# A change to a kernel

A Trainium2 kernel in raw Bass. Each change is traced through the code before it is run; then its result is given, and at the end why.

## The inputs

From the reference program:

~~~python
D_MODEL = 1024
BATCH = 1
SEQ = 1024
DEPTH = 1
PLE_DIM = 256
BRANCH_WIDTH = D_MODEL // 2
HEAD_DIM = 128
RET_HEADS = BRANCH_WIDTH // HEAD_DIM
GDN_HEADS = BRANCH_WIDTH // HEAD_DIM
LRU_WIDTH = BRANCH_WIDTH
LRU_BLOCKS = 8
LRU_C = 8.0
CONV_WIDTH = 4
CHUNK = 64
N_BRANCHES = 3
ROPE_BASE = 10000.0
N_EXPERTS = 64
TOP_K = 8
N_GROUPS = 8
TOPK_GROUPS = 4
EXPERT_FF = 256
SHARED_FF = 256
ROUTED_SCALE = 2.5
MOE_BLOCK = 256
LN_EPS = 1e-5
DN_ALPHA = (2 * DEPTH) ** 0.25
DN_BETA = (8 * DEPTH) ** -0.25
IN_SPLITS = (BRANCH_WIDTH, BRANCH_WIDTH, BRANCH_WIDTH, BRANCH_WIDTH,
             3 * BRANCH_WIDTH, BRANCH_WIDTH, GDN_HEADS, GDN_HEADS,
             LRU_WIDTH, LRU_WIDTH,
             N_BRANCHES * D_MODEL)
D_IN = sum(IN_SPLITS)
kernel_name = 'hybrid_ret_gdn_rglru_moe_deepnorm'
~~~

The reference program's inputs, by name, type and shape:

~~~text
x: float32 [1, 1024, 1024]
p: float32 [1, 1, 1024, 256]
ln_in_g: float32 [1024]
ln_in_b: float32 [1024]
w_in: float32 [1, 1024, 8200]
b_in: float32 [1, 8200]
ret_norm_g: float32 [1, 512]
ret_norm_b: float32 [1, 512]
gdn_conv_w: float32 [1, 4, 1536]
gdn_a_log: float32 [1, 4]
gdn_dt_bias: float32 [1, 4]
gdn_norm_g: float32 [1, 128]
lru_conv_w: float32 [1, 4, 512]
lru_conv_b: float32 [1, 512]
lru_w_r: float32 [1, 8, 64, 64]
lru_b_r: float32 [1, 512]
lru_w_i: float32 [1, 8, 64, 64]
lru_b_i: float32 [1, 512]
lru_lambda: float32 [1, 512]
w_branch: float32 [1, 3, 512, 1024]
w_out: float32 [1, 1024, 1024]
ln1_g: float32 [1, 1024]
ln1_b: float32 [1, 1024]
router_w: float32 [1, 1024, 64]
router_b: float32 [1, 64]
exp_w_gu: float32 [1, 64, 1024, 512]
exp_w_down: float32 [1, 64, 256, 1024]
sh_w_gu: float32 [1, 1024, 512]
sh_w_down: float32 [1, 256, 1024]
ple_w_e: float32 [1, 256, 1024]
ple_w_g: float32 [1, 1024, 1024]
ple_b_g: float32 [1, 1024]
ln2_g: float32 [1, 1024]
ln2_b: float32 [1, 1024]
~~~

## The kernel

This version passes the check below. Parts that the changes do not touch are left out, as marked.

~~~python
import math
from contextlib import ExitStack
import numpy as np
import concourse.bass as bass
from concourse import mybir
F32 = mybir.dt.float32
I32 = mybir.dt.int32
ALU = mybir.AluOpType
ACT = mybir.ActivationFunctionType
AX = mybir.AxisListType
P = 128
SEQ = 1024
D = 1024
NT = SEQ // P
KD = D // P
W = 512
H = 4
CH = W // P
# ... lines 19 to 29 stand in the diff
GS = NE // NG
PLE = 256
LEVELS = 7
# ... lines 33 to 43 left out
COLS = {}
def _col_plan():
    at = 0
# ... lines 47 to 53 left out
CONSTS = {}
def rank_rows(r):
    for last, rows in ((2, 216), (4, 192), (8, 176), (16, 168), (24, 152), (32, 144), (36, 136)):
# ... lines 57 to 67 stand in the diff
N_CONSTS = _const_plan()
GAMMA = [1.0 - 2.0 ** (-5 - h) for h in range(H)]
def constant_table():
    out = np.zeros((P, N_CONSTS), np.float32)
    def put(name, a):
        at, n = CONSTS[name]
        out[:, at:at + n] = np.asarray(a, np.float32).reshape(P, n)
    i = np.arange(P)
    row, col = i[:, None], i[None, :]
# ... lines 77 to 92 left out
    put("rqdec", qdec)
    put("rkdec", np.exp(lg[None, :] * (P - 1.0 - row)) * scale)
    inv = np.float32(10000.0) ** (-np.linspace(0.0, 1.0, 64, dtype=np.float32))
# ... lines 96 to 103 stand in the diff
    def link(ins):
# ... lines 105 to 108 left out
ARENA = 53000
def build(nc, a, out):
    ctx = ExitStack()
    with ctx:
# ... lines 113 to 120 left out
            nc.all_engine_barrier()
# ... lines 122 to 128 stand in the diff
        top = [0]
        def carve(n, at=None):
            at0 = top[0] if at is None else at
            if at is None:
                top[0] += n
            assert at0 + n <= ARENA, (at0, n)
            return A[:, at0:at0 + n]
        cst = carve(N_CONSTS)
        cols = carve(N_COLS)
        def const(name):
            at, n = CONSTS[name]
            return cst[:, at:at + n]
# ... lines 141 to 143 left out
        ident = const("ident")
# ... lines 145 to 157 left out
        pads_in = nc.alloc_semaphore(name="pads_in")
# ... lines 159 to 164 left out
        O_W = ARENA - KD * D
# ... lines 166 to 173 left out
        def lay(start, end):
            at = [start]
            def take(n):
                at[0] += n
                assert at[0] <= end, (at[0], end)
                return A[:, at[0] - n:at[0]]
            return take
        def tok3(ap):
            return ap.rearrange("p (t c) -> p t c", t=NT)
        def row(name, lo, n):
            return a[name][lo:lo + n].rearrange("(a n) -> a n", a=1).broadcast_to([P, n])
# ... lines 185 to 201 left out
        take = lay(top[0], top[0] + CH * SEQ)
        yr = carve(CH * SEQ).rearrange("p (c s) -> p c s", c=CH)
        h = tok3(carve(NT * D, L_RAW))
        g_row, b_row = take(D), take(D)
# ... lines 206 to 212 stand in the diff
        qTs, kTs, qTd, sT, on, yt = (carve(W) for _ in range(6))
# ... lines 214 to 219 left out
        a_zero, a_pad = sem("a_zero"), sem("a_pad")
# ... lines 221 to 240 left out
        with nc.Block() as block:
            @block.sync
            def _(sp):
# ... lines 244 to 247 left out
                for i in range(2, 4):
# ... lines 249 to 262 stand in the diff
                    sp.wait_ge(r_grp, g - 1)
# ... lines 264 to 269 left out
            def _(pe):
# ... lines 271 to 370 left out
            def _(act):
                act.dma_start(ident, a["consts"][:, 0:P]).then_inc(a_id, 16)
                act.dma_start(g_row, row("ln_in_g", 0, D)).then_inc(a_gb, 16)
                act.dma_start(b_row, row("ln_in_b", 0, D)).then_inc(a_gb, 16)
                act.dma_start(cst[:, P:N_CONSTS], a["consts"][:, P:N_CONSTS]).then_inc(a_par, 16)
                act.dma_start(cols, a["cols"]).then_inc(a_par, 16)
                for i in range(2 * NT):
                    t, j = i // 2, i % 2
                    act.wait_ge(a_tp, i + 1)
# ... lines 380 to 386 stand in the diff
                    act.wait_ge(r_job, job + 1)
# ... lines 388 to 503 left out
            def _(pool):
                nc.gpsimd.memset(nhalf, -0.5).then_inc(a_rstd, 1)
                pool.wait_ge(a_rstd, 1)
# ... lines 507 to 512 stand in the diff
                    nc.gpsimd.tensor_scalar(rs, var, 1.0 / P, LN_EPS, ALU.mult, ALU.add).then_inc(r_rstd, 1)
# ... lines 514 to 750 left out
                def update(i):
                    s, t = i // NT, i % NT
                    pe.wait_ge(i_Pc, i - NT + 1)
                    pe.wait_ge(i_Tc, i - NT + 1)
                    if i >= NT + 2:
                        pe.wait_ge(i_X, i - NT - 1)
                    for hh in range(H):
                        if s < LEVELS - 1:
                            last = nc.tensor.matmul(hd(PS[:, 4 + i % 2, :], hh), hd(Xt[:, t, :], hh), hd(Pm[i % 2], hh),
                                                    start=True, stop=True)
                        else:
                            last = nc.tensor.matmul(hd(PS[:, 4 + i % 2, :], hh), hd(Pm[i % 2], hh), hd(Xt[:, t, :], hh),
                                                    start=True, stop=True)
                    last.then_inc(i_U, 1)
                def turn(i):
                    t = i % NT
                    if i < NT:
                        pe.wait_ge(p_X0, t + 1)
                        src = Xt
                    else:
                        pe.wait_ge(i_X, i - NT + 1)
                        src = X
                    if i >= 2:
                        pe.wait_ge(i_Tc, i - 1)
                    for hh in range(H):
                        last = nc.tensor.transpose(hd(PS[:, i % 2, :], hh), hd(src[:, t, :], hh), ident)
                    last.then_inc(i_T, 1)
# ... lines 778 to 1158 left out
        take = lay(M_W0 + M_SLOT, G_Y)
# ... lines 1160 to 1294 left out
        AC, R2 = after_mT, after_mT + NT * D
        R3, R3_END = O_W, ARENA - 540
        take = lay(R3_END, ARENA)
        pos_i = take(NT * TOPK).bitcast(I32)
        slot_i = take(NBLK).bitcast(I32)
# ... lines 1300 to 1303 left out
        take = lay(R2, R3)
# ... lines 1305 to 1312 left out
        E_GU = R2 + 3264
# ... lines 1314 to 1316 left out
        E_ROWS = E_GU + KD * 2 * FF + 2 * D
# ... lines 1318 to 1325 left out
        tot, off = (take(NT * NE) for _ in range(2))
        cnt, nblk, spill, one_e, cap_e, base_e = (take(NE) for _ in range(6))
        upto, eq_e, place = take(NE), take(NE), take(NE)
# ... lines 1329 to 1334 stand in the diff
        take = lay(R3, R3_END)
        hid = take(2 * SEQ).rearrange("p (f s) -> p f s", f=2)
        pt = take(NT * PLE).rearrange("p (t n) -> p t n", t=NT)
        pT = take(2 * SEQ).rearrange("p (f s) -> p f s", f=2)
        bg_row = take(D)
        pg = [carve(HALF, R3 + i * HALF) for i in range(2)]
        GU, DN = KD * 2 * FF, 2 * D
        NS = NE - 1
# ... lines 1343 to 1355 stand in the diff
        i_row, o_row = (take(2).bitcast(I32)[:, 0:1] for _ in range(2))
# ... lines 1357 to 1363 left out
        o_job, o_res, o_chain, o_stat, o_rstd, o_n, o_tp, o_hT, o_st = (sem("o_" + n) for n in (
            "job", "res", "chain", "stat", "rstd", "norm", "tp", "hT", "st"))
        e_par, e_lg, e_sc, e_chain, e_g, e_st, e_msk, e_tot, e_cnt, e_rank, e_cap, e_cols, e_rows, e_tab, e_pos = (
            sem("e_" + n) for n in ("par", "logits", "scores", "chain", "gates", "store", "mask", "totals", "count", "rank",
# ... lines 1368 to 1376 stand in the diff
            "gate", "xt", "xa", "xv", "g", "u", "sl", "hid", "dn", "ya", "yv", "out"))
        (s_w, s_idx, s_in, s_gate, s_xt, s_xe, s_gu, s_sl, s_hid, s_dn, s_y, s_out) = (sem("s_" + n) for n in (
# ... lines 1379 to 1392 stand in the diff
            return eng.value_load(spills[0:1, 0:1], min_val=1, max_val=OVB)
        def by_k(ap, n):
            return ap[:, 0:KD * n].rearrange("p (k n) -> p k n", k=KD)
        def by_f(ap, n):
            return ap[:, 0:2 * n].rearrange("p (f n) -> p f n", f=2)
        def bank4(b, n):
            return PS[:, b, 0:4 * n].rearrange("p (k n) -> p k n", k=4)
        def bank2(b, n):
            return PS[:, b, 0:2 * n].rearrange("p (f n) -> p f n", f=2)
        with nc.Block() as block:
            @block.sync
            def _(sp):
# ... lines 1405 to 1415 left out
                sp.dma_start(bg_row, row("ple_b_g", 0, D)).then_inc(f_bg, 16)
                wg_v = a["ple_w_g"].rearrange("(k p) n -> p k n", p=P)
# ... lines 1418 to 1429 stand in the diff
                        sp.wait_ge(f_dn, 2 * NT)
                    elif r == 1:
                        sp.wait_ge(f_pl, 2 * NT)
                    elif r < RING:
# ... lines 1434 to 1440 stand in the diff
                        sp.wait_ge(x_dn, chunks(r - RING + 1))
                    sp.dma_start(dn[r % RING], dn_v[bass.ds(e, 1)].rearrange("a p f n -> p (a f) n")).then_inc(x_wd[r % RING], 16)
# ... lines 1443 to 1446 left out
                slot_v = slot_d.rearrange("(b p) a -> b (p a)", p=P)
# ... lines 1448 to 1453 left out
                sp.wait_ge(x_u, NS - RING + 1)
                sp.dma_start(n_g, row("ln2_g", 0, D)).then_inc(n_par, 16)
                sp.dma_start(n_b, row("ln2_b", 0, D)).then_inc(n_par, 16)
                sp.wait_ge(x_u, NS - RING + 2)
                sp.wait_ge(x_dn, chunks(NS - RING + 2))
                n = n_spills(sp)
# ... lines 1460 to 1466 stand in the diff
                for i in range(4):
# ... lines 1468 to 1474 left out
            def _(pe):
# ... lines 1476 to 1570 left out
                for q in range(2 * NT):
# ... lines 1572 to 1581 left out
                    last.then_inc(f_pl, 1)
# ... lines 1583 to 1586 left out
                                                start=(f == 0), stop=(f == 1))
# ... lines 1588 to 1606 stand in the diff
                        for f in range(2):
                            last = nc.tensor.matmul(PS[0:n, bank + j, :], hid[:, f, lo:lo + n], weights[:, f, j * HALF:(j + 1) * HALF],
                                                    start=(f == 0), stop=(f == 1))
                    return last
                def down_two(weights, hid, n, bank):
                    for f in range(2):
                        for j in range(2):
                            last = nc.tensor.matmul(PS[64 * j:64 * j + n, bank, :], hid[:, f, P:P + n], weights[:, f, j * HALF:(j + 1) * HALF],
                                                    start=(f == 0), stop=(f == 1))
                    return last
                def down_four(weights, hid, n, bank):
                    for f in range(2):
                        for j in range(2):
                            at = 64 * j + 32 * f
# ... lines 1621 to 1657 stand in the diff
                        pe.wait_ge(x_ya, chunks(r - 1) + 1)
                        pe.wait_ge(x_yv, chunks(r - 1) + 1)
# ... lines 1660 to 1685 stand in the diff
                    pe.wait_ge(s_y, 2 * j + 2)
                    down(dn[RING - 1], by_f(hidT[1], P), 0, P, 6).then_inc(s_dn, 1)
            @block.scalar
            def _(act):
# ... lines 1690 to 1696 left out
                for q in range(4):
# ... lines 1698 to 1703 left out
                    nc.scalar.activation(up[q % 2], PS[:, 5 + 2 * (q % 2), :], ACT.Copy).then_inc(f_up, 1)
                for i in range(NT // 2):
                    act.wait_ge(f_tp, i + 1)
                    nc.scalar.activation(pT[:, :, 2 * i * P:(2 * i + 2) * P].rearrange("p f (t s) -> p t f s", t=2),
                                         PS[:, 4 + i % 2, :].rearrange("p (t f s) -> p t f s", t=2, f=2),
                                         ACT.Copy).then_inc(f_pT, 1)
# ... lines 1710 to 1717 stand in the diff
                        act.wait_ge(x_out, 16 * chunks(r - 1))
                    act.wait_ge(x_dn, c + 1)
                    last = nc.scalar.activation(out[r % 2][0:n, 0:HALF], PS[0:n, bank, :], ACT.Copy, scale=gate[r % 2][0:n, :])
                    if n <= 32:
# ... lines 1722 to 1750 stand in the diff
            @block.vector
            def _(v):
# ... lines 1753 to 1824 left out
                link(nc.vector.tensor_scalar(place[0:NE, :], const("ranks")[0:NE, :], rank_col, None, ALU.is_equal))
                link(nc.vector.tensor_tensor(eq_e[0:NE, :], place[0:NE, :], const("caps")[0:NE, :], ALU.mult))
# ... lines 1827 to 1860 left out
                for q in range(2 * NT):
                    t, j = q // 2, q % 2
                    v.wait_ge(f_dn, q + 1)
                    dst = acc[:, t, j * HALF:(j + 1) * HALF]
# ... lines 1865 to 1867 left out
                v.wait_ge(f_acc, 2 * NT)
                def ple_logits(q):
                    j = q // NT
                    v.wait_ge(f_pl, 2 * q + 1)
                    if q >= 2:
# ... lines 1873 to 1878 stand in the diff
                    v.wait_ge(f_pl, 2 * q + 2)
                    v.wait_ge(f_sg, q + 1)
                    link(nc.vector.tensor_tensor(pg[q % 2], pg[q % 2], PS[:, 4 + q % 2, :], ALU.mult))
                    dst = acc[:, t, j * HALF:(j + 1) * HALF]
                    nc.vector.tensor_tensor(dst, dst, pg[q % 2], ALU.add).then_inc(f_pr, 1)
                    if q + 1 < 2 * NT:
# ... lines 1885 to 1894 stand in the diff
                        v.wait_ge(x_out, 16 * chunks(r - 1))
                    v.wait_ge(x_gate, c + 1)
                    if n <= 32:
                        v.wait_ge(x_ya, c + 1)
                        for j in range(2):
                            dst = out[r % 2][0:n, j * HALF:(j + 1) * HALF]
                            last = nc.vector.scalar_tensor_tensor(dst, PS[64 * j + 32:64 * j + 32 + n, bank, :], g, dst,
                                                                  ALU.mult, ALU.add)
                        last.then_inc(x_yv, 1)
                        return
                    v.wait_ge(x_dn, c + 1)
                    src = PS[0:n, bank + 1, :] if n > 64 else PS[64:64 + n, bank, :]
                    nc.vector.tensor_scalar(out[r % 2][0:n, HALF:2 * HALF], src, g, None, ALU.mult).then_inc(x_yv, 1)
                def gates_in(r):
                    e = table(v, rank_e, r, NE - 1)
# ... lines 1910 to 1954 stand in the diff
                link = chained(v, n_chain)
# ... lines 1956 to 1963 left out
            def _(pool):
                for t in range(NT):
                    rstd_tile(pool, rstd, mv, t, o_stat, o_rstd, 0)
                for q in range(4):
                    half, f = q // 2, q % 2
                    hs = hid[:, f, half * HALF:(half + 1) * HALF]
# ... lines 1970 to 1976 stand in the diff
# ... lines 1977 to 1979 left out
# ... lines 1980 to 2027 stand in the diff
                    pool.wait_ge(s_idx, 2 * j + 2)
                    pool.wait_ge(s_xt, j + 1)
                    pool.wait_ge(s_gate, j + 1)
# ... lines 2031 to 2043 stand in the diff
# ... lines 2044 to 2047 left out
def lay_out(inputs):
# ... lines 2049 to 2052 left out
    def put(name, v):
        at, n = COLS[name]
        cols[:, at:at + n] = np.reshape(v, (n, P)).T
# ... lines 2056 to 2073 left out
    before = np.broadcast_to(np.arange(NG)[None, :] < np.arange(NG)[:, None], (NT, NG, NG))
# ... lines 2075 to 2091 left out
~~~

## The check

Each version is built for the chip and then run in the instruction-level simulator with its race detector on. The run must end, and the outputs must be finite and agree with the reference within bounds. A version can fail by a data race, a semaphore race, a deadlock, NaN or inf, wrong values, a read of memory that it has not written, or a refusal by the build. The simulator fills memory that was never written with NaN and refuses most reads of bytes that still belong to an earlier tile. The race detector takes semaphore waits and drains, with what follows from them, as order. Queue order serves between TensorE's matmuls and transposes, except in the row-tile case below; on another engine it does not order a compute instruction's write after an earlier compute instruction's read, whatever the distance. It also counts as data races, when nothing orders them, two engines on one PSUM bank and 32-partition quadrant, reads included; two matmuls from different row tiles of one tiling mode into one bank and quadrant; and two Pool instructions in which different Q7 cores both read or both write the same 16 partitions, the cores being counted from each operand's start partition. A wait on an engine's compute instruction covers its earlier compute instructions. Most reads of SBUF or PSUM bytes last written under another tensor's name are refused, padding included.

## Change 1, to the kernel above

~~~diff
--- before.py
+++ after.py
@@ -19,11 +19,12 @@
 HALF = 512
 NE = 64
 FF = 256
-HX = D + NE
 OVB = NE
 NBLK = 2 * NE + OVB
 RING = 5
-PADR = P
+PADR = 2 * P
+QD = D // 4
+QC = QD // 32
 SLOTS_AT = 9
 TOPK = 8
 NG = 8
@@ -57,11 +58,20 @@
         if r < last:
             return rows
     return P
+def place_order():
+    double = [r for r in range(NE - 1) if rank_rows(r) > P]
+    single = [r for r in range(NE - 1) if rank_rows(r) == P]
+    at = {r: (i + 0.5) / len(double) for i, r in enumerate(double)}
+    at.update({r: i / (len(single) - 1) for i, r in enumerate(single)})
+    return sorted(range(NE - 1), key=lambda r: (at[r], r)) + [NE - 1]
+PLACES = place_order()
+def place_rows(q):
+    return rank_rows(PLACES[q])
 def _const_plan():
     at = 0
     for name, n in (("ident", P), ("upper", P), ("level", LEVELS * P), ("rmask", H * P), ("rqdec", H * P),
                     ("rkdec", H), ("cos", NT * 64), ("sin", NT * 64),
-                    ("ranks", NE), ("caps", NE)):
+                    ("ranks", NE), ("caps", NE), ("quad", 1)):
         CONSTS[name] = (at, n)
         at += n
     return at
@@ -96,8 +106,9 @@
     ang = np.arange(SEQ, dtype=np.float32)[:, None] * inv[None, :].astype(np.float32)
     put("cos", np.cos(ang.astype(np.float32)).reshape(NT, P, 64).transpose(1, 0, 2))
     put("sin", np.sin(ang.astype(np.float32)).reshape(NT, P, 64).transpose(1, 0, 2))
-    put("ranks", np.broadcast_to(np.arange(NE), (P, NE)))
-    put("caps", np.broadcast_to([rank_rows(r) for r in range(NE)], (P, NE)))
+    put("ranks", np.broadcast_to(PLACES, (P, NE)))
+    put("caps", np.broadcast_to([place_rows(q) for q in range(NE)], (P, NE)))
+    put("quad", np.arange(P) // 32)
     return out
 def chained(eng, sem, start=0):
     n = [start]
@@ -122,7 +133,8 @@
         A = ctx.enter_context(nc.sbuf_tensor("arena", [P, ARENA], F32))
         PS = ctx.enter_context(nc.psum_tensor("banks", [P, 8, 512], F32))
         h_d = nc.dram_tensor("h_scratch", (P, NT, D), F32).ap()
-        hx_d = nc.dram_tensor("hx_scratch", (SEQ + PADR, HX), F32).ap()
+        hx_d = nc.dram_tensor("hx_scratch", (SEQ + PADR, D), F32).ap()
+        gt_d = nc.dram_tensor("gt_scratch", (SEQ + PADR, NE), F32).ap()
         acc_d = nc.dram_tensor("acc_scratch", (SEQ + PADR, D), F32).ap()
         slot_d = nc.dram_tensor("slot_scratch", (NBLK * P, 1), F32).ap()
         y_d = {n: nc.dram_tensor(f"y_{n}_scratch", (P, CH, SEQ), F32).ap() for n in ("ret", "lru")}
@@ -206,7 +218,7 @@
         st = take(NT * 12).rearrange("p (t j s) -> p t j s", t=NT, j=2)
         mv = take(NT * 2).rearrange("p (t s) -> p t s", t=NT)
         rstd = take(NT)
-        zero, pad_id = take(HX), take(P)
+        zero, pad_id = take(D), take(2 * P)
         ring = r_ring
         top[0] += 2 * KD * W + 3 * W
         qr, kr, kd, ta, tb = (carve(W) for _ in range(5))
@@ -249,14 +261,16 @@
                     sp.dma_start(h[:, 2 * i:2 * i + 2, :], xv[:, 2 * i:2 * i + 2, :]).then_inc(a_x[i], 16)
                 sp.dma_start(bias3, row("b_in", 0, 3 * W)).then_inc(r_par, 16)
                 sp.dma_start(ring[1], w_cols(R_GROUPS[1], W)).then_inc(r_w[1], 16)
-                sp.dma_start(pad_id, row("pad_id", 0, P)).then_inc(a_pad, 16)
+                for i in range(2):
+                    sp.dma_start(pad_id[:, i * P:(i + 1) * P], row("pad_id", 0, P)).then_inc(a_pad, 16)
                 sp.wait_ge(a_zero, 1)
-                sp.dma_start(hx_d[SEQ:SEQ + PADR, :], zero).then_inc(pads_in, 16)
-                sp.dma_start(acc_d[SEQ:SEQ + PADR, :], zero[:, 0:D]).then_inc(pads_in, 16)
-                sp.wait_ge(a_pad, 16)
-                slot_v = slot_d.rearrange("(b p) a -> b (p a)", p=P)
-                sp.dma_start(slot_v[0:P, :], pad_id).then_inc(pads_in, 16)
-                sp.dma_start(slot_v[P:NBLK, :], pad_id[0:OVB, :]).then_inc(pads_in, 16)
+                for i in range(2):
+                    pads = slice(SEQ + i * P, SEQ + (i + 1) * P)
+                    sp.dma_start(hx_d[pads, :], zero).then_inc(pads_in, 16)
+                    sp.dma_start(acc_d[pads, :], zero).then_inc(pads_in, 16)
+                    sp.dma_start(gt_d[pads, :], zero[:, 0:NE]).then_inc(pads_in, 16)
+                sp.wait_ge(a_zero, 2)
+                sp.dma_start(slot_d.rearrange("(b p) a -> b (p a)", p=2 * P), pad_id[0:NBLK // 2, :]).then_inc(pads_in, 16)
                 sp.wait_ge(a_h, NT)
                 sp.dma_start(h_d, h).then_inc(h_saved, 16)
                 for g in range(2, 6):
@@ -380,7 +394,7 @@
                     nc.scalar.activation(hT[:, 4 * j:4 * j + 4, t * P:(t + 1) * P],
                                          PS[:, 4 + i % 4, :].rearrange("p (c s) -> p c s", c=4), ACT.Copy).then_inc(a_hT, 1)
                 act.wait_ge(a_par, 32)
-                act.wait_ge(pads_in, 64)
+                act.wait_ge(pads_in, 112)
                 def lru_evacuate(job):
                     g, j = job // 8, job % 8
                     half = (j % 2) * HALF
@@ -507,6 +521,8 @@
                 for t in range(NT):
                     rstd_tile(pool, rstd, mv, t, a_stat, a_rstd, 1)
                 nc.gpsimd.memset(zero, 0.0).then_inc(a_zero, 1)
+                pool.wait_ge(a_pad, 32)
+                nc.gpsimd.tensor_scalar(pad_id[:, P:2 * P], pad_id[:, P:2 * P], float(P), None, ALU.add).then_inc(a_zero, 1)
                 var, rs = stat4[:, H:2 * H], stat4[:, 2 * H:3 * H]
                 for t in range(NT):
                     pool.wait_ge(r_var, t + 1)
@@ -1329,6 +1345,7 @@
         over = take(NT * NE)
         e_col = take(6)
         slot_f, spill_f = take(P), take(P)
+        slot_q = carve(4 * P, R2 + 2 * D + NT * 15)
         we = carve(2 * D, R2).rearrange("p (f n) -> p f n", f=2)
         up = [carve(HALF, R2 + i * HALF) for i in range(2)]
         wg = carve(KD * D, base).rearrange("p (j k n) -> p j k n", j=2, k=KD)
@@ -1343,13 +1360,18 @@
         gu = [carve(GU, at).rearrange("p (k n) -> p k n", k=KD) for at in (E_GU, base, base + GU, hT_at, hT_at + GU)]
         dn = [carve(DN, at).rearrange("p (f n) -> p f n", f=2) for at in [E_GU + GU] + [AC + i * DN for i in range(RING - 1)]]
         sl, hidT = ([carve(2 * rank_rows(0), R2 + (2 * n + i) * 2 * rank_rows(0)) for i in range(2)] for n in range(2))
-        xgA, xgB = ([carve(HX, E_ROWS + (2 * n + i) * HX) for i in range(2)] for n in range(2))
-        xg_spill = carve(HX, E_ROWS + 4 * HX)
-        yo_spill = carve(D, E_ROWS + 5 * HX)
-        assert 8 * rank_rows(0) <= 2 * D and E_ROWS + 5 * HX + D <= R3
-        xT = [carve(KD * rank_rows(0), R3 + 2048 + i * KD * rank_rows(0)) for i in range(2)]
+        rows_at = lay(E_ROWS, R3)
+        xgA = [rows_at(4 * QD) for _ in range(2)]
+        xgB = [rows_at(3 * QD) for _ in range(2)]
+        gtA, gtB = ([rows_at(NE) for _ in range(2)] for _ in range(2))
+        xg_spill, gt_spill, yo_spill = rows_at(D), rows_at(NE), rows_at(D)
+        quad_i = rows_at(4 * P).bitcast(I32)
+        X_SIZE = KD * 224
+        assert 8 * rank_rows(0) <= 2 * D and rank_rows(0) <= 224
+        xT = [carve(X_SIZE, R3 + 2048 + i * X_SIZE) for i in range(2)]
         yoA = [carve(D, at) for at in (R3, R2 + 2 * D)]
-        yoB = [carve(D, at) for at in (R3 + D, R3 + 2048 + 2 * KD * rank_rows(0))]
+        yoB = [carve(D, at) for at in (R3 + D, R3 + 2048 + 2 * X_SIZE)]
+        assert 2048 + 2 * X_SIZE + D <= 2 * SEQ + NT * PLE + 2 * SEQ + D
         take = lay(R3 + 2 * SEQ + NT * PLE + 2 * SEQ + D, R3_END)
         gateA, gateB = ([take(2)[:, 0:1] for _ in range(2)] for _ in range(2))
         gate_spill = take(2)[:, 0:1]
@@ -1368,9 +1390,9 @@
                                     "capacity", "cols", "rows", "tables", "pos"))
         e_slots = [sem(f"e_slots{i}") for i in range(2)]
         f_w, f_p, f_bg, f_wg, f_we = (sem("f_" + n) for n in ("w", "p", "bg", "wg", "we"))
-        f_gu, f_sl, f_up, f_hid, f_dn, f_acc, f_tp, f_pT, f_pl, f_lg, f_sg, f_pr, f_chain, f_st, f_sl2, f_stp, f_int = (
+        f_gu, f_sl, f_up, f_hid, f_dn, f_acc, f_tp, f_pT, f_pl, f_lg, f_sg, f_pr, f_chain, f_st, f_sl2, f_slq, f_stp, f_int = (
             sem("f_" + n) for n in ("gu", "sl", "up", "hid", "dn", "acc", "tp", "pT", "pl", "lg", "sg", "pr", "chain", "st",
-                                    "slots_in", "slots_t", "slots_int"))
+                                    "slots_in", "slots_quad", "slots_t", "slots_int"))
         x_wg, x_wd = ([sem(f"x_w{n}{i}") for i in range(RING)] for n in "gd")
         x_inA, x_inB = ([sem(f"x_in{n}{i}") for i in range(2)] for n in "AB")
         (x_gate, x_xt, x_xa, x_xv, x_g, x_u, x_sl, x_hid, x_dn, x_ya, x_yv, x_out) = (sem("x_" + n) for n in (
@@ -1379,14 +1401,24 @@
             "w", "idx", "in", "gate", "xt", "xe", "gu", "sl", "hid", "dn", "y", "out"))
         n_go, n_par, n_in = sem("n_go"), sem("n_par"), [sem(f"n_in{i}") for i in range(4)]
         n_chain, n_stat, n_rstd, n_out, n_st = (sem("n_" + n) for n in ("chain", "stat", "rstd", "out", "st"))
-        gu_v = a["exp_w_gu"].rearrange("e (k p) n -> e p k n", p=P)
+        gu_v = a["exp_w_gu"].rearrange("e (q c j) n -> e q j c n", q=4, c=QC)
+        gk_v = a["exp_w_gu"].rearrange("e (k p) n -> e p k n", p=P)
+        hq_d = hx_d.rearrange("s (q c) -> (s q) c", q=4)
         dn_v = a["exp_w_down"].rearrange("e (f p) n -> e p f n", p=P)
         def v4(ap):
             return ap.rearrange("p (t g e) -> p t g e", t=NT, g=NG)
         def more(r):
-            return rank_rows(r) - P
+            return place_rows(r) - P
+        def groups(r):
+            return -(-more(r) // 32)
+        def width(r):
+            return P + 32 * groups(r)
+        def landed(r, second):
+            return sum(16 * ((groups(q) if second else 4) + 1) for q in range(r % 2, r + 1, 2) if more(q) or not second)
         def chunks(r):
             return sum(2 if more(q) else 1 for q in range(r))
+        def pair(r):
+            return 2 * (r % 3)
         def table(eng, ap, i, most):
             return eng.value_load(ap[0:1, bass.ds(i, 1)], min_val=0, max_val=most)
         def n_spills(eng):
@@ -1418,12 +1450,16 @@
                 for j in range(2):
                     sp.dma_start(wg[:, j, :, :], wg_v[:, :, j * HALF:(j + 1) * HALF]).then_inc(f_wg, 16)
                 sp.wait_ge(o_n, NT)
-                sp.dma_start(hx_d[0:SEQ, 0:D].rearrange("(t p) d -> p t d", p=P), h).then_inc(o_st, 16)
+                sp.dma_start(hx_d[0:SEQ, :].rearrange("(t p) d -> p t d", p=P), h).then_inc(o_st, 16)
                 sp.wait_ge(e_g, 1)
-                sp.dma_start(hx_d[0:SEQ, D:HX].rearrange("(t p) e -> p t e", p=P),
+                sp.dma_start(gt_d[0:SEQ, :].rearrange("(t p) e -> p t e", p=P),
                              G.rearrange("p (t e) -> p t e", t=NT)).then_inc(e_st, 16)
                 sp.wait_ge(f_hid, 4)
                 sp.dma_start(we, a["ple_w_e"].rearrange("(f p) n -> p f n", p=P)).then_inc(f_we, 16)
+                def gate_up_in(dst, e, done):
+                    for q in range(4):
+                        sp.dma_start(dst[32 * q:32 * (q + 1), :, :],
+                                     gu_v[bass.ds(e, 1), q].rearrange("a j c n -> j (a c) n")).then_inc(done, 16)
                 def weights_in(r):
                     e = table(sp, rank_e, r, NE - 1)
                     if r == 0:
@@ -1434,7 +1470,7 @@
                         sp.wait_ge(f_pl, 4 * NT)
                     else:
                         sp.wait_ge(x_u, r - RING + 1)
-                    sp.dma_start(gu[r % RING], gu_v[bass.ds(e, 1)].rearrange("a p k n -> p (a k) n")).then_inc(x_wg[r % RING], 16)
+                    gate_up_in(gu[r % RING], e, x_wg[r % RING])
                     if 0 < r < RING:
                         sp.wait_ge(f_st, 16)
                     elif r:
@@ -1460,7 +1496,7 @@
                 with sp.Fori(0, n) as j:
                     e = table(sp, spill_e, j, NE - 1)
                     sp.wait_ge(s_dn, j + 1)
-                    sp.dma_start(gu[RING - 1], gu_v[bass.ds(e, 1)].rearrange("a p k n -> p (a k) n")).then_inc(s_w, 16)
+                    sp.dma_start(gu[RING - 1], gk_v[bass.ds(e, 1)].rearrange("a p k n -> p (a k) n")).then_inc(s_w, 16)
                     sp.dma_start(dn[RING - 1], dn_v[bass.ds(e, 1)].rearrange("a p f n -> p (a f) n")).then_inc(s_w, 16)
                 sp.wait_ge(n_go, 1)
                 av = acc_d[0:SEQ, :].rearrange("(t p) d -> p t d", p=P)
@@ -1588,19 +1624,19 @@
                     last.then_inc(f_pl, 1)
                     if q == SLOTS_AT:
                         pe.wait_ge(f_sl2, 32)
+                        pe.wait_ge(f_slq, 1)
                         nc.tensor.transpose(PS[:, 0, 0:P], slot_f, ident)
-                        nc.tensor.transpose(PS[:, 0, P:NBLK], spill_f[0:OVB, :], ident[0:OVB, 0:OVB]).then_inc(f_stp, 1)
-                def transposes(rows, n):
-                    for k in range(KD):
-                        last = nc.tensor.transpose(PS[:, k // 4, (k % 4) * n:(k % 4 + 1) * n], rows[0:n, k * P:(k + 1) * P],
-                                                   ident[0:n, 0:n])
-                    return last
+                        nc.tensor.transpose(PS[:, 0, P:NBLK], spill_f[0:OVB, :], ident[0:OVB, 0:OVB])
+                        for g in range(4):
+                            last = nc.tensor.matmul(PS[:, 1, g * P:(g + 1) * P],
+                                                    slot_q[:, g * P:(g + 1) * P], ident, start=True, stop=True)
+                        last.then_inc(f_stp, 1)
                 def gate_up(weights, x, n, bank, part):
                     for f in range(2):
                         for k in range(KD):
                             last = nc.tensor.matmul(PS[:, bank + part, f * n:(f + 1) * n],
                                                     weights[:, k, part * FF + f * P:part * FF + (f + 1) * P],
-                                                    by_k(x, n)[:, k, :], start=(k == 0), stop=(k == KD - 1))
+                                                    x[:, k, 0:n], start=(k == 0), stop=(k == KD - 1))
                     return last
                 def down(weights, hid, lo, n, bank):
                     for j in range(2):
@@ -1621,37 +1657,26 @@
                             last = nc.tensor.matmul(PS[at:at + n, bank, :], hid[:, f, P:P + n], weights[:, f, j * HALF:(j + 1) * HALF],
                                                     start=True, stop=True, tile_position=(0, at))
                     return last
-                def rows_in(r):
-                    c = chunks(r)
-                    pe.wait_ge(x_inA[r % 2], 16 * (r // 2) + 16)
-                    if c:
-                        pe.wait_ge(x_xa, c)
-                        pe.wait_ge(x_xv, c)
-                    else:
-                        pe.wait_ge(f_int, 1)
-                    transposes(xgA[r % 2], P).then_inc(x_xt, 1)
-                def more_rows_in(r):
-                    c = chunks(r)
-                    pe.wait_ge(x_inB[r % 2], 16 * (r // 2) + 16)
-                    pe.wait_ge(x_xa, c + 1)
-                    pe.wait_ge(x_xv, c + 1)
-                    transposes(xgB[r % 2], more(r)).then_inc(x_xt, 1)
+                def hidden(r):
+                    n = place_rows(r)
+                    pe.wait_ge(x_wg[r % RING], 64 * (r // RING) + 64)
+                    pe.wait_ge(x_xt, chunks(r + 1))
+                    if r >= 3:
+                        pe.wait_ge(x_hid, r - 2)
+                        pe.wait_ge(x_ya, chunks(r - 2))
+                        pe.wait_ge(x_yv, chunks(r - 2))
+                    x = by_k(xT[r % 2], width(r))
+                    gate_up(gu[r % RING], x, n, pair(r), 0).then_inc(x_g, 1)
+                    gate_up(gu[r % RING], x, n, pair(r), 1).then_inc(x_u, 1)
                 pe.sem_inc(s_dn, 1)
-                rows_in(0)
-                more_rows_in(0)
+                pe.wait_ge(f_int, 1)
+                hidden(0)
                 for r in range(NS):
-                    n, c = rank_rows(r), chunks(r)
-                    pe.wait_ge(x_wg[r % RING], 16 * (r // RING) + 16)
-                    pe.wait_ge(x_xa, chunks(r + 1))
-                    pe.wait_ge(x_xv, chunks(r + 1))
-                    if r >= 2:
-                        pe.wait_ge(x_hid, r - 1)
-                        pe.wait_ge(x_ya, chunks(r - 1))
-                        pe.wait_ge(x_yv, chunks(r - 1))
-                    gate_up(gu[r % RING], xT[r % 2], n, 2 + 2 * (r % 2), 0).then_inc(x_g, 1)
-                    gate_up(gu[r % RING], xT[r % 2], n, 2 + 2 * (r % 2), 1).then_inc(x_u, 1)
+                    n = place_rows(r)
+                    if r == 1:
+                        pe.wait_ge(f_pr, 2 * NT)
                     if r + 1 < NS:
-                        rows_in(r + 1)
+                        hidden(r + 1)
                     pe.wait_ge(x_hid, r + 1)
                     pe.wait_ge(x_wd[r % RING], 16 * (r // RING) + 16)
                     if r:
@@ -1660,26 +1685,28 @@
                     else:
                         pe.wait_ge(f_pr, 2 * NT)
                     down(dn[r % RING], by_f(hidT[r % 2], n), 0, P, 6).then_inc(x_dn, 1)
-                    if r + 1 < NS and more(r + 1):
-                        more_rows_in(r + 1)
-                    own = 2 + 2 * (r % 2)
                     if more(r) > 64:
-                        down(dn[r % RING], by_f(hidT[r % 2], n), P, more(r), own).then_inc(x_dn, 1)
+                        down(dn[r % RING], by_f(hidT[r % 2], n), P, more(r), pair(r)).then_inc(x_dn, 1)
                     elif more(r) > 32:
-                        down_two(dn[r % RING], by_f(hidT[r % 2], n), more(r), own).then_inc(x_dn, 1)
+                        down_two(dn[r % RING], by_f(hidT[r % 2], n), more(r), pair(r)).then_inc(x_dn, 1)
                     elif more(r):
-                        down_four(dn[r % RING], by_f(hidT[r % 2], n), more(r), own).then_inc(x_dn, 1)
+                        down_four(dn[r % RING], by_f(hidT[r % 2], n), more(r), pair(r)).then_inc(x_dn, 1)
                 n = n_spills(pe)
                 with pe.Fori(0, n) as j:
-                    pe.wait_ge(s_in, 16 * j + 16)
-                    pe.wait_ge(x_xa, chunks(NS))
-                    pe.wait_ge(x_xv, chunks(NS))
-                    transposes(xg_spill, P).then_inc(s_xt, 1)
+                    pe.wait_ge(s_in, 32 * j + 32)
+                    pe.wait_ge(x_hid, NS - 2)
+                    pe.wait_ge(x_ya, chunks(NS - 2))
+                    pe.wait_ge(x_yv, chunks(NS - 2))
+                    for k in range(KD):
+                        last = nc.tensor.transpose(PS[:, k // 4, (k % 4) * P:(k % 4 + 1) * P], xg_spill[:, k * P:(k + 1) * P], ident)
+                    last.then_inc(s_xt, 1)
                     pe.wait_ge(s_w, 32 * j + 32)
                     pe.wait_ge(s_xe, 2 * j + 2)
                     pe.wait_ge(x_hid, NS - 1)
-                    gate_up(gu[RING - 1], xT[1], P, 4, 0)
-                    gate_up(gu[RING - 1], xT[1], P, 4, 1).then_inc(s_gu, 1)
+                    pe.wait_ge(x_ya, chunks(NS - 1))
+                    pe.wait_ge(x_yv, chunks(NS - 1))
+                    gate_up(gu[RING - 1], by_k(xT[1], P), P, 2, 0)
+                    gate_up(gu[RING - 1], by_k(xT[1], P), P, 2, 1).then_inc(s_gu, 1)
                     pe.wait_ge(s_hid, j + 1)
                     pe.wait_ge(x_ya, chunks(NS))
                     pe.wait_ge(x_yv, chunks(NS))
@@ -1710,8 +1737,6 @@
                 for q in range(2 * NT):
                     act.wait_ge(f_lg, q + 1)
                     nc.scalar.activation(pg[q % 2], pg[q % 2], ACT.Sigmoid).then_inc(f_sg, 1)
-                def x_half(r, lo, n):
-                    nc.scalar.activation(by_k(xT[r % 2], rank_rows(r))[:, 0:4, lo:lo + n], bank4(0, n), ACT.Copy).then_inc(x_xa, 1)
                 def y_half(r, out, gate, n, c, bank):
                     act.wait_ge(x_gate, c + 1)
                     if r >= 2:
@@ -1722,29 +1747,25 @@
                         last = nc.scalar.activation(out[r % 2][0:n, HALF:2 * HALF], PS[64:64 + n, bank, :], ACT.Copy,
                                                     scale=gate[r % 2][0:n, :])
                     last.then_inc(x_ya, 1)
-                act.wait_ge(x_xt, 1)
-                x_half(0, 0, P)
-                act.wait_ge(x_xt, 2)
-                x_half(0, P, more(0))
+                def outputs(r):
+                    y_half(r, yoA, gateA, P, chunks(r), 6)
+                    if more(r):
+                        y_half(r, yoB, gateB, more(r), chunks(r) + 1, pair(r))
                 for r in range(NS):
-                    n, c, c1 = rank_rows(r), chunks(r), chunks(r + 1)
+                    n = place_rows(r)
                     act.wait_ge(x_g, r + 1)
-                    nc.scalar.activation(by_f(sl[r % 2], n), bank2(2 + 2 * (r % 2), n), ACT.Silu).then_inc(x_sl, 1)
-                    if r + 1 < NS:
-                        act.wait_ge(x_xt, c1 + 1)
-                        x_half(r + 1, 0, P)
-                    y_half(r, yoA, gateA, P, c, 6)
-                    if r + 1 < NS and more(r + 1):
-                        act.wait_ge(x_xt, c1 + 2)
-                        x_half(r + 1, P, more(r + 1))
-                    if more(r):
-                        y_half(r, yoB, gateB, more(r), c + 1, 2 + 2 * (r % 2))
+                    if r >= 2:
+                        act.wait_ge(x_hid, r - 1)
+                    nc.scalar.activation(by_f(sl[r % 2], n), bank2(pair(r), n), ACT.Silu).then_inc(x_sl, 1)
+                    if r:
+                        outputs(r - 1)
+                outputs(NS - 1)
                 n = n_spills(act)
                 with act.Fori(0, n) as j:
                     act.wait_ge(s_xt, j + 1)
                     nc.scalar.activation(by_k(xT[1], P)[:, 0:4, :], bank4(0, P), ACT.Copy).then_inc(s_xe, 1)
                     act.wait_ge(s_gu, j + 1)
-                    nc.scalar.activation(by_f(sl[1], P), bank2(4, P), ACT.Silu).then_inc(s_sl, 1)
+                    nc.scalar.activation(by_f(sl[1], P), bank2(2, P), ACT.Silu).then_inc(s_sl, 1)
                     act.wait_ge(s_gate, j + 1)
                     act.wait_ge(s_dn, j + 2)
                     nc.scalar.activation(yo_spill[:, 0:HALF], PS[:, 6, :], ACT.Copy, scale=gate_spill).then_inc(s_y, 1)
@@ -1873,6 +1894,18 @@
                         v.wait_ge(f_pr, q - 1)
                     nc.vector.tensor_tensor(pg[q % 2], PS[:, 6 + q % 2, :], bg_row[:, j * HALF:(j + 1) * HALF],
                                             ALU.add).then_inc(f_lg, 1)
+                def turn(rows, r, lo, n):
+                    x = by_k(xT[r % 2], width(r))[:, :, lo:lo + 32 * n].rearrange("p c (g i) -> p g c i", i=32)
+                    src = rows[r % 2][:, 0:n * QD].rearrange("p (g c j) -> p g c j", g=n, j=32)
+                    nc.vector.transpose(x, src).then_inc(x_xt, 1)
+                def rows_in(r):
+                    if r >= 2:
+                        v.wait_ge(x_u, r - 1)
+                    v.wait_ge(x_inA[r % 2], landed(r, False))
+                    turn(xgA, r, 0, 4)
+                    if more(r):
+                        v.wait_ge(x_inB[r % 2], landed(r, True))
+                        turn(xgB, r, P, groups(r))
                 ple_logits(0)
                 for q in range(2 * NT):
                     j, t = q // NT, q % NT
@@ -1885,10 +1918,11 @@
                         ple_logits(q + 1)
                     if q == SLOTS_AT:
                         v.wait_ge(f_stp, 1)
+                        nc.vector.tensor_scalar(quad_i, PS[:, 1, :], 4.0, const("quad"), ALU.mult, ALU.add)
                         nc.vector.tensor_copy(slot_i, PS[:, 0, 0:NBLK]).then_inc(f_int, 1)
+                    if q == 2 * NT - 2:
+                        rows_in(0)
                 v.sem_inc(s_y, 2)
-                def x_half(r, lo, n):
-                    nc.vector.tensor_copy(by_k(xT[r % 2], rank_rows(r))[:, 4:8, lo:lo + n], bank4(1, n)).then_inc(x_xv, 1)
                 def y_half(r, out, gate, n, c, bank):
                     g = gate[r % 2][0:n, :]
                     if r >= 2:
@@ -1910,45 +1944,44 @@
                     if r >= 2:
                         v.wait_ge(x_ya, chunks(r - 1))
                         v.wait_ge(x_yv, chunks(r - 1))
-                    v.wait_ge(x_inA[r % 2], 16 * (r // 2) + 16)
-                    nc.vector.tensor_scalar(gateA[r % 2], xgA[r % 2][:, bass.ds(e + D, 1)], 1.0, None, ALU.mult).then_inc(x_gate, 1)
+                    v.wait_ge(x_inA[r % 2], landed(r, False))
+                    nc.vector.tensor_scalar(gateA[r % 2], gtA[r % 2][:, bass.ds(e, 1)], 1.0, None, ALU.mult).then_inc(x_gate, 1)
                     if more(r):
-                        v.wait_ge(x_inB[r % 2], 16 * (r // 2) + 16)
-                        nc.vector.tensor_scalar(gateB[r % 2][0:more(r), :], xgB[r % 2][0:more(r), bass.ds(e + D, 1)], 1.0, None,
+                        v.wait_ge(x_inB[r % 2], landed(r, True))
+                        nc.vector.tensor_scalar(gateB[r % 2][0:more(r), :], gtB[r % 2][0:more(r), bass.ds(e, 1)], 1.0, None,
                                                 ALU.mult).then_inc(x_gate, 1)
+                def outputs(r):
+                    y_half(r, yoA, gateA, P, chunks(r), 6)
+                    if more(r):
+                        y_half(r, yoB, gateB, more(r), chunks(r) + 1, pair(r))
                 v.wait_ge(e_tab, 2)
                 gates_in(0)
-                v.wait_ge(x_xt, 1)
-                x_half(0, 0, P)
-                v.wait_ge(x_xt, 2)
-                x_half(0, P, more(0))
+                v.wait_ge(f_pl, 4 * NT)
                 for r in range(NS):
-                    n, c, c1 = rank_rows(r), chunks(r), chunks(r + 1)
+                    n = place_rows(r)
+                    if r + 1 < NS:
+                        rows_in(r + 1)
+                        gates_in(r + 1)
                     v.wait_ge(x_sl, r + 1)
                     v.wait_ge(x_u, r + 1)
-                    nc.vector.tensor_tensor(by_f(hidT[r % 2], n), by_f(sl[r % 2], n), bank2(3 + 2 * (r % 2), n),
+                    if r >= 2:
+                        v.wait_ge(x_dn, chunks(r - 1))
+                    nc.vector.tensor_tensor(by_f(hidT[r % 2], n), by_f(sl[r % 2], n), bank2(pair(r) + 1, n),
                                             ALU.mult).then_inc(x_hid, 1)
-                    if r + 1 < NS:
-                        v.wait_ge(x_xt, c1 + 1)
-                        x_half(r + 1, 0, P)
-                        gates_in(r + 1)
-                    y_half(r, yoA, gateA, P, c, 6)
-                    if r + 1 < NS and more(r + 1):
-                        v.wait_ge(x_xt, c1 + 2)
-                        x_half(r + 1, P, more(r + 1))
-                    if more(r):
-                        y_half(r, yoB, gateB, more(r), c + 1, 2 + 2 * (r % 2))
+                    if r:
+                        outputs(r - 1)
+                outputs(NS - 1)
                 n = n_spills(v)
                 with v.Fori(0, n) as j:
                     e = table(v, spill_e, j, NE - 1)
-                    v.wait_ge(s_in, 16 * j + 16)
+                    v.wait_ge(s_in, 32 * j + 32)
                     v.wait_ge(s_y, 2 * j + 2)
-                    nc.vector.tensor_scalar(gate_spill, xg_spill[:, bass.ds(e + D, 1)], 1.0, None, ALU.mult).then_inc(s_gate, 1)
+                    nc.vector.tensor_scalar(gate_spill, gt_spill[:, bass.ds(e, 1)], 1.0, None, ALU.mult).then_inc(s_gate, 1)
                     v.wait_ge(s_xt, j + 1)
                     nc.vector.tensor_copy(by_k(xT[1], P)[:, 4:8, :], bank4(1, P)).then_inc(s_xe, 1)
                     v.wait_ge(s_sl, j + 1)
                     v.wait_ge(s_gu, j + 1)
-                    nc.vector.tensor_tensor(by_f(hidT[1], P), by_f(sl[1], P), bank2(5, P), ALU.mult).then_inc(s_hid, 1)
+                    nc.vector.tensor_tensor(by_f(hidT[1], P), by_f(sl[1], P), bank2(3, P), ALU.mult).then_inc(s_hid, 1)
                     v.wait_ge(s_gate, j + 1)
                     v.wait_ge(s_dn, j + 2)
                     nc.vector.tensor_scalar(yo_spill[:, HALF:2 * HALF], PS[:, 7, :], gate_spill, None, ALU.mult).then_inc(s_y, 1)
@@ -1970,7 +2003,7 @@
                     pool.wait_ge(f_sl, q + 1)
                     pool.wait_ge(f_up, q + 1)
                     nc.gpsimd.tensor_tensor(hs, hs, up[q % 2], ALU.mult).then_inc(f_hid, 1)
-                pool.wait_ge(pads_in, 64)
+                pool.wait_ge(pads_in, 112)
                 pool.wait_ge(e_pos, 1)
                 for t in range(NT):
                     for k in range(TOPK):
@@ -1980,48 +2013,59 @@
                         nc.gpsimd.indirect_dma_start(
                             out=slot_d, out_offset=bass.IndirectOffsetOnAxis(ap=pos_i[:, i:i + 1], axis=0),
                             in_=tok_id[:, t:t + 1], in_offset=None).then_inc(e_slots[i % 2], 16)
-                def gather(rows, block, n, done):
+                def gather(rows, table, at, n, done):
                     nc.gpsimd.indirect_dma_start(
-                        out=rows[0:n, :], out_offset=None, in_=hx_d,
-                        in_offset=bass.IndirectOffsetOnAxis(ap=slot_i[0:n, block:block + 1], axis=0)).then_inc(done, 16)
+                        out=rows[0:n, :], out_offset=None, in_=table,
+                        in_offset=bass.IndirectOffsetOnAxis(ap=at, axis=0)).then_inc(done, 16)
+                def gather_place(r):
+                    block, i = 2 * PLACES[r], r % 2
+                    for g in range(4):
+                        gather(xgA[i][:, g * QD:(g + 1) * QD], hq_d, quad_i[:, g * P + block:g * P + block + 1], P, x_inA[i])
+                    gather(gtA[i], gt_d, slot_i[:, block:block + 1], P, x_inA[i])
+                    if more(r):
+                        for g in range(groups(r)):
+                            gather(xgB[i][:, g * QD:(g + 1) * QD], hq_d, quad_i[:, g * P + block + 1:g * P + block + 2], P, x_inB[i])
+                        gather(gtB[i], gt_d, slot_i[0:more(r), block + 1:block + 2], more(r), x_inB[i])
                 def add_rows(rows, block, n):
                     nc.gpsimd.indirect_dma_start(
                         out=acc_d, out_offset=bass.IndirectOffsetOnAxis(ap=slot_i[0:n, block:block + 1], axis=0),
                         in_=rows[0:n, :], in_offset=None, compute_op=ALU.add).then_inc(x_out, 16)
-                pool.wait_ge(o_st, 16)
-                pool.wait_ge(e_st, 16)
-                pool.wait_ge(f_int, 1)
-                gather(xgA[0], 0, P, x_inA[0])
-                gather(xgB[0], 1, more(0), x_inB[0])
-                gather(xgA[1], 2, P, x_inA[1])
-                gather(xgB[1], 3, more(1), x_inB[1])
-                for r in range(NS):
-                    q = r + 2
-                    if q < NS:
-                        pool.wait_ge(x_xt, chunks(r + 1))
-                        pool.wait_ge(x_gate, chunks(r + 1))
-                        gather(xgA[r % 2], 2 * q, P, x_inA[r % 2])
-                        if more(q):
-                            gather(xgB[r % 2], 2 * q + 1, more(q), x_inB[r % 2])
-                    elif q == NS:
-                        gather(xg_spill, 2 * NS, P, s_in)
-                    c = chunks(r)
+                def add_place(r):
+                    c, block = chunks(r), 2 * PLACES[r]
                     if c:
                         pool.wait_ge(x_out, 16 * c)
                     else:
                         pool.wait_ge(f_st, 16)
                     pool.wait_ge(x_ya, c + 1)
                     pool.wait_ge(x_yv, c + 1)
-                    add_rows(yoA[r % 2], 2 * r, P)
+                    add_rows(yoA[r % 2], block, P)
                     if more(r):
-                        pool.wait_ge(x_out, 16 * c + 16)
                         pool.wait_ge(x_ya, c + 2)
                         pool.wait_ge(x_yv, c + 2)
-                        add_rows(yoB[r % 2], 2 * r + 1, more(r))
+                        add_rows(yoB[r % 2], block + 1, more(r))
+                pool.wait_ge(f_sl2, 32)
+                nc.gpsimd.tensor_copy(slot_q.rearrange("p (g q i) -> p g q i", g=4, q=4),
+                                      slot_f.rearrange("p (g i) -> p g i", g=4).unsqueeze(2).broadcast_to([P, 4, 4, 32])).then_inc(f_slq, 1)
+                pool.wait_ge(o_st, 16)
+                pool.wait_ge(e_st, 16)
+                pool.wait_ge(f_int, 1)
+                gather_place(0)
+                gather_place(1)
+                for r in range(2, NS + 3):
+                    if r < NS:
+                        pool.wait_ge(x_xt, chunks(r - 1))
+                        pool.wait_ge(x_gate, chunks(r - 1))
+                        gather_place(r)
+                    elif r == NS:
+                        gather(xg_spill, hx_d, slot_i[:, 2 * NS:2 * NS + 1], P, s_in)
+                        gather(gt_spill, gt_d, slot_i[:, 2 * NS:2 * NS + 1], P, s_in)
+                    if 0 <= r - 4 < NS:
+                        add_place(r - 4)
+                add_place(NS - 1)
                 pool.wait_ge(x_out, 16 * chunks(NS))
                 n = n_spills(pool)
                 with pool.Fori(0, n) as j:
-                    pool.wait_ge(s_in, 16 * j + 16)
+                    pool.wait_ge(s_in, 32 * j + 32)
                     pool.nop(nofuse=True)
                     nc.gpsimd.tensor_copy(o_row, slot_i[:, bass.ds(j + 2 * NS, 1)]).then_inc(s_idx, 1)
                     nc.gpsimd.tensor_copy(i_row, slot_i[:, bass.ds(j + 2 * NS + 1, 1)]).then_inc(s_idx, 1)
@@ -2031,13 +2075,15 @@
                     pool.nop(nofuse=True)
                     nc.gpsimd.indirect_dma_start(out=xg_spill, out_offset=None, in_=hx_d,
                                                  in_offset=bass.IndirectOffsetOnAxis(ap=i_row, axis=0)).then_inc(s_in, 16)
+                    nc.gpsimd.indirect_dma_start(out=gt_spill, out_offset=None, in_=gt_d,
+                                                 in_offset=bass.IndirectOffsetOnAxis(ap=i_row, axis=0)).then_inc(s_in, 16)
                     pool.wait_ge(s_y, 2 * j + 4)
                     pool.nop(nofuse=True)
                     nc.gpsimd.indirect_dma_start(out=acc_d, out_offset=bass.IndirectOffsetOnAxis(ap=o_row, axis=0),
                                                  in_=yo_spill, in_offset=None, compute_op=ALU.add).then_inc(s_out, 16)
                     pool.wait_ge(s_out, 16 * j + 16)
                     pool.nop(nofuse=True)
-                pool.wait_ge(s_in, 16 * n + 16)
+                pool.wait_ge(s_in, 32 * n + 32)
                 pool.nop(nofuse=True)
                 pool.sem_inc(n_go, 1)
                 for t in range(NT):
~~~

### Trace

1. Hunks in order, without judgement.
- Constants: `HX` is gone, `PADR = 2 * P`, `QD` is 256, `QC` is 8. `PLACES` orders ranks, and a `quad` column is added.
- DRAM: `hx_d` narrows to D and `gt_d` (gates) is new.
- First block: `zero` becomes D wide and `pad_id` 2*P wide. `pads_in` is now 112, `a_zero` reaches 2, `a_pad` 32.
- Expert buffers: `slot_q`, `xgA`/`xgB` in quarters, `gtA`/`gtB`, `quad_i`, and `xT` of `X_SIZE`.
- SP: gate-up weights come in four DMAs per place (64 on `x_wg`).
- PE: the row transposes go; `hidden(r)` uses banks `pair(r)`, `pair(r)+1`, one place ahead of `down`.
- ACT: no `x_half`; `outputs(r - 1)` follows Silu of place r.
- DVE: `rows_in` transposes into `xT`; `rows_in(r+1)` and `gates_in(r+1)` move to the head of trip r; `outputs(r - 1)` moves to its tail.
- Pool: gathers by quarter, adds delayed to `add_place(r - 4)`, spill counts on `s_in` doubled.

2. Does `pads_in` reach 112? Two trips of three DMAs give 96, and the `slot_d` DMA adds 16. The sum is 112, matching both waits. `slot_d` viewed with p = 256 has 192*128/256 = 96 rows, and `pad_id[0:NBLK // 2, :]` is 96 by 256. The second half is raised by P after `wait_ge(a_pad, 32)`, and SP waits for `a_zero` 2. This agrees.

3. Space. The `take` area has 4096 words: rows 2048, `st` 96, `mv` 16, `rstd` 8, `zero` 1024 and `pad_id` 256 make 3448. The rows area was 5*1088 + 1024 = 6464 words. It is now 2048 + 1536 + 256 + 1024 + 64 + 1024 + 512 = 6464, so the old assertion covers it exactly. For `xT`: 2048 + 2*1792 + 1024 = 6656, below 7168. The most `more` is 88, three groups, width 224. No overrun here.

4. Order of places. Ranks 0 to 35 exceed 128 rows (36 of them); ranks 36 to 62 are single (27). The keys are 0 for rank 36, 0.5/36 for rank 0, 1/26 for rank 37, 1.5/36 for rank 1. So `PLACES` begins 36, 0, 37, 1. Then `more(0)` is 0, `chunks(1)` is 1, `chunks(2)` is 3 and `chunks(3)` is 4.

5. Can the first rows arrive? Pool waits `f_sl2`, copies `slot_q` and raises `f_slq`. PE at q = 9 waits for it, then writes banks 0 and 1 and raises `f_stp`. DVE converts both, and `f_int` on the second instruction covers the first. Pool then issues places 0 and 1. Place 0 needs `landed(0, False)` = 16*5 = 80, and five gathers post 80. `rows_in(0)` at q = 14 can finish. `xT[0]` covers R3+2048 to R3+3840, which was `pt`; pT, beginning at R3+4096, is not touched there. `xT[1]` does reach into pT, and `v.wait_ge(f_pl, 4 * NT)` stands before its `rows_in(1)`.

6. Trip r = 0 on DVE. `gates_in(0)` has run. `rows_in(1)` waits `x_inA[1]` 80 and `x_inB[1]` 16*(3+1) = 64. `gates_in(1)` has r below 2, so it does not wait on outputs. Then the product for place 0 waits `x_sl` 1 and `x_u` 1, which PE `hidden(0)` and ACT supply. `x_hid` becomes 1. `if r:` is false, so no outputs are issued. DVE has not raised `x_yv` yet.

7. Trip r = 1 on DVE. `rows_in(2)` waits `x_u` 1 and then the gathers of place 2. Pool issues those after `x_xt` and `x_gate` reach `chunks(1)` = 1; both do. So the transposes pass. Next comes `gates_in(2)`, whose kept lines are:
`if r >= 2:` / `v.wait_ge(x_ya, chunks(r - 1))` / `v.wait_ge(x_yv, chunks(r - 1))`.
With r = 2 they ask for `chunks(1)` = 1 on each.

8. Who can raise `x_yv` to 1? The only printed increments are in DVE's `y_half`, called from `outputs`. `outputs(0)` stands at the end of this same trip, after `gates_in(2)`. Could ACT's `x_ya` help? ACT in its trip 1 waits `x_g` 2, runs Silu and then `outputs(0)`, so `x_ya` can reach 1. That leaves `x_yv` at 0. DVE handles its own stream in order (strict FIFO by the Trainium skill's PSUM page), so the wait blocks the instruction that would meet it.

9. Might an earlier count satisfy it? The only extra start increments shown near it are `v.sem_inc(s_y, 2)` and `pe.sem_inc(s_dn, 1)`, on other semaphores. In the code before, `y_half(r - 1)` ran in trip r - 1, ahead of `gates_in(r + 1)` in trip r, so the same wait was met. The change moved outputs one trip later and gates to the head, but kept `chunks(r - 1)`. The wait also guards something real: `gateA[2 % 2]` is the buffer that `outputs(0)` reads.

10. Effect on the others. PE does `hidden(0)`, `hidden(1)` and `down` of place 0, then can compute `hidden(2)` in banks 4 and 5. It stops waiting for `x_hid` 2. Pool at r = 4 waits `x_xt` `chunks(3)` and `x_gate`, which never come; it has added nothing. ACT waits `x_hid` 1 for place 2 and then at `outputs(1)` waits for `x_dn`. SP waits on `x_u`. No engine raises `x_yv`.

11. Remaining places. `add_place` no longer waits `x_out` between a place's two adds; the first add needs place 0's `x_yv`, so this comes after the block. `hidden(r)` waits `x_hid`, `x_ya` and `x_yv` for r - 3, which matches three bank pairs. The 32-by-32 vector transposes have block dimensions 32 on both sides. Pool's lag alone forms no cycle: `add_place(v - 3)` at Pool step v + 1 needs only DVE trip v - 2. Users of the rows area before the gathers are partly in left-out lines and are not judged.

12. Weighing. The self-wait of DVE in trip 1 holds on every schedule and for any input: `gates_in(2)` needs `x_yv` 1, and its only source is later in the same queue. Nothing certain was found ahead of it. The forecast is a hang.

Verdict before the run: it deadlocks (chance of passing: 3 in 100).

### Result

The version deadlocked.

~~~text
DeadlockException: Deadlock detected!
simulate(): machine quiescent with 6 timeline(s) still parked — deadlock:
  Core 0: DVE waits for an instruction of its own.
  The program has branches, so an instruction said to be still to come may never run.
  Core 0: DVE is stuck at I-13954 (EventSemaphore, just before kernel.py:1948): x_yv (Sem186) is 0 and must be >= 1. DVE I-13967 (TensorScalarPtr, kernel.py:1941) would add 1, but comes 6 instructions after this wait, on the same engine; 98 more instructions would add to it.
  Core 0: PL is stuck at I-16831 (RegisterMove, just before kernel.py:2017): x_gate (Sem176) is 3 and must be >= 4. DVE I-13955 (TensorScalarPtr, kernel.py:1948) would add 1, but comes 2 instructions after I-13954, where DVE is stuck; 95 more instructions would add to it.
  Core 0: SP is stuck at I-18803 (FusedRegOps, just before kernel.py:1478): x_dn (Sem184) is 1 and must be >= 3. PE I-9706 (Matmult, kernel.py:1644) would add 1, but comes 5 instructions after I-9701, where PE is stuck; 97 more instructions would add to it.
  Core 0: ACT is stuck at I-12748 (Activation, kernel.py:1745): x_dn (Sem184) is 1 and must be >= 2. PE I-9706 (Matmult, kernel.py:1644) would add 1, but comes 5 instructions after I-9701, where PE is stuck; 97 more instructions would add to it.
  Core 0: PE is stuck at I-9701 (EventSemaphore, just before kernel.py:1644): x_hid (Sem183) is 1 and must be >= 2. DVE I-13964 (TensorTensor, kernel.py:1969) would add 1, but comes 4 instructions after I-13954, where DVE is stuck; 61 more instructions would add to it.
~~~

## Trying a fix

Steps 7 to 9 found it: DVE's `gates_in(2)` waits for `x_yv` 1 (it is 0), while `outputs(0)` stands later in trip 1. A repair must overwrite a gate only after its last reader, so `gates_in(r + 1)` belongs behind `outputs(r - 1)`, keeping both waits.

~~~diff
--- before.py
+++ after.py
@@ -1962,5 +1962,4 @@
                     if r + 1 < NS:
                         rows_in(r + 1)
-                        gates_in(r + 1)
                     v.wait_ge(x_sl, r + 1)
                     v.wait_ge(x_u, r + 1)
@@ -1971,4 +1970,6 @@
                     if r:
                         outputs(r - 1)
+                    if r + 1 < NS:
+                        gates_in(r + 1)
                 outputs(NS - 1)
                 n = n_spills(v)
~~~

`outputs(r - 1)` now brings `x_yv` to `chunks(r)` before `gates_in(r + 1)` asks for it, and ACT reaches the same `x_ya` count after its Silu. Pool's `gather_place(r + 1)` needs gates only up to place r - 1, written in trip r - 2, so the later gates close no new cycle. Counts and space stay as they were. A race or wrong values that the hang hid, perhaps through a left-out line, remain the main risk. Chance of passing: 73 in 100.

The patched version passed the check.

The run confirms that the printed order now completes and agrees with the reference in the simulator; the patched version was not run on a chip. The patch cures the fault and keeps the pipelining. It gives up only the gate copies' place ahead of the product. Moving `outputs(r - 1)` ahead of the early `gates_in(r + 1)` would meet the wait too, but hold the product behind those outputs; no run tried it.

## Why change 1 failed

The deciding rule is that VectorE's queue is strict FIFO, as the Trainium skill's PSUM page states; the message confirms the order. By that rule a chip would hang too (not run).

Before the change, the outputs of a place stood one trip ahead of the gate copy that reuses their buffer, so the kept wait named increments already earlier in the queue.

The trace in hindsight. The forecast was right. Steps 7 and 8 decided it. Step 10 has two false statements. "SP waits on `x_u`": PE finishes `hidden(2)`, so `x_u` is 3. In `weights_in(6)` the `x_u` wait for 2 passes, and SP stops at `x_dn` 1 of `chunks(2)` = 3. "waits `x_xt` `chunks(3)` and `x_gate`, which never come": `rows_in(2)` brings `x_xt` to 1 + 2 + 1 = 4, which is `chunks(3)`; only `x_gate` is short, at 3. Step 11 only placed the missing `x_out` wait between a place's two adds after the block and did not judge it; the patched version keeps that form and passes, which clears it for the simulator only. Step 11 left earlier users of the rows area unjudged because lines were missing; the pass shows no fault there in the simulator.

To carry over. When software pipelining moves a consumer or a producer across trips of an in-order engine's loop, recheck every kept wait on that engine: the increment that meets it must not come later in the same engine's stream, nor depend through other engines on an instruction that does.
